# Prompt attention: the order in which selected and window units of a short and a long query tile are interleaved, and the output-bank numbering that goes with it

A Trainium2 kernel in raw Bass, reviewed for correctness before it was run.

## The reference

~~~python
import jax, jax.numpy as jnp
from jax import lax
import numpy as np
D_MODEL = 1024
BATCH = 1
SEQ = 1024
DEPTH = 1
DEC_BATCH = 8
DEC_SEQ = 4
PAST_LEN = 1024
PAGE_SIZE = 128
N_HEADS = 8
HEAD_DIM = 64
N_KV_HEADS = 2
GROUP = N_HEADS // N_KV_HEADS
NSA_WIDTH = N_HEADS * HEAD_DIM
KV_WIDTH = N_KV_HEADS * HEAD_DIM
CMP_LEN = 32
CMP_STRIDE = 16
CMP_HIDDEN = 128
SLC_BLK = 64
TOP_N = 16
WINDOW = 512
Q_BLOCK = 128
ROPE_THETA = 10000.0
ATTN_SCALE = HEAD_DIM ** -0.5
FORCE_BONUS = 1e4
NEG_INF = -1e30
GMLP_WIDTH = 512
GMLP_GROUPS = 8
GMLP_GROUP_DIM = GMLP_WIDTH // GMLP_GROUPS
GMLP_CHUNK = 128
N_MEM = 256
CROSS_HEADS = 4
CROSS_HEAD_DIM = D_MODEL // CROSS_HEADS
CROSS_SCALE = CROSS_HEAD_DIM ** -0.5
D_FF = -(-8 * D_MODEL // (3 * 256)) * 256
NORM_EPS = 1e-6
IN_SIZES = (NSA_WIDTH, KV_WIDTH, KV_WIDTH, KV_WIDTH, KV_WIDTH, KV_WIDTH, KV_WIDTH, N_HEADS * 3,
            GMLP_WIDTH, GMLP_WIDTH, D_MODEL, D_MODEL)
IN_WIDTH = sum(IN_SIZES)
IN_SPLITS = tuple(sum(IN_SIZES[:i + 1]) for i in range(len(IN_SIZES) - 1))
kernel_name = 'nsa_gmlp_hybrid_step'
def rms_norm(x, g):
    xf = x.astype(jnp.float32)
    y = xf * lax.rsqrt(jnp.mean(xf * xf, axis=-1, keepdims=True) + NORM_EPS)
    return (y * g.astype(jnp.float32)).astype(x.dtype)
def layer_norm(x, g, b):
    xf = x.astype(jnp.float32)
    xc = xf - jnp.mean(xf, axis=-1, keepdims=True)
    var = jnp.mean(xc * xc, axis=-1, keepdims=True)
    return (xc * lax.rsqrt(var + NORM_EPS) * g.astype(jnp.float32) + b.astype(jnp.float32)).astype(x.dtype)
def rope(x, pos):
    half = HEAD_DIM // 2
    inv_freq = ROPE_THETA ** (-jnp.arange(half, dtype=jnp.float32) / half)
    ang = pos.astype(jnp.float32)[:, None] * inv_freq[None, :]
    shape = (pos.shape[0],) + (1,) * (x.ndim - 3) + (half,)
    cos, sin = jnp.cos(ang).reshape(shape), jnp.sin(ang).reshape(shape)
    xf = x.astype(jnp.float32)
    x1, x2 = xf[..., :half], xf[..., half:]
    return jnp.concatenate([x1 * cos - x2 * sin, x2 * cos + x1 * sin], axis=-1).astype(x.dtype)
def mixer_inputs(h, w_in, pos):
    B, S, _ = h.shape
    q, kc, vc, ks, vs, kw, vw, gn, u, v, ga, gb = jnp.split(h @ w_in, IN_SPLITS, axis=-1)
    heads = lambda t: t.reshape(B, S, N_KV_HEADS, HEAD_DIM)
    q = rope(q.reshape(B, S, N_KV_HEADS, GROUP, HEAD_DIM), pos)
    gn = jax.nn.sigmoid(gn.reshape(B, S, N_KV_HEADS, GROUP, 3))
    return (q, rope(heads(kc), pos), heads(vc), rope(heads(ks), pos), heads(vs),
            rope(heads(kw), pos), heads(vw), gn, jax.nn.gelu(u), jax.nn.gelu(v), ga, gb)
def masked_softmax(s, mask):
    s = jnp.where(mask, s, NEG_INF)
    e = jnp.where(mask, jnp.exp(s - jnp.max(s, axis=-1, keepdims=True)), 0.0)
    return e / jnp.maximum(jnp.sum(e, axis=-1, keepdims=True), 1e-30)
def attend_shared(q, k, v, mask):
    s = jnp.einsum('bqhgd,bkhd->bhgqk', q, k).astype(jnp.float32) * ATTN_SCALE
    p = masked_softmax(s, mask)
    return jnp.einsum('bhgqk,bkhd->bqhgd', p.astype(v.dtype), v), p
def attend_gathered(q, k, v, mask):
    s = jnp.einsum('bqhgd,bqhkd->bqhgk', q, k).astype(jnp.float32) * ATTN_SCALE
    p = masked_softmax(s, mask[:, :, :, None, :])
    return jnp.einsum('bqhgk,bqhkd->bqhgd', p.astype(v.dtype), v)
def cmp_chunk_proj(rows, w1):
    B, L = rows.shape[:2]
    c = rows.reshape(B, L // CMP_STRIDE, CMP_STRIDE, N_KV_HEADS, HEAD_DIM)
    lead = jnp.einsum('bcshd,sdf->bchf', c, w1[:CMP_STRIDE])
    trail = jnp.einsum('bcshd,sdf->bchf', c, w1[CMP_STRIDE:])
    return lead, trail
def cmp_finish(lead, trail, pe, w1, w2):
    pre = lead[:, :-1] + trail[:, 1:] + jnp.einsum('sd,sdf->f', pe, w1)
    return jnp.einsum('bnhf,fd->bnhd', jax.nn.gelu(pre), w2)
def cmp_to_slc_weights(n_cmp, n_slc):
    cs = jnp.arange(n_cmp)[:, None] * CMP_STRIDE
    ss = jnp.arange(n_slc)[None, :] * SLC_BLK
    shared = jnp.minimum(cs + CMP_LEN, ss + SLC_BLK) - jnp.maximum(cs, ss)
    return jnp.maximum(shared, 0).astype(jnp.float32) / CMP_LEN
def nsa_attend(q, qpos, gn, ck, cv, cend, n_slc, gather_sel, kw, vw, kwpos):
    B, Q = q.shape[:2]
    o_cmp, p_cmp = attend_shared(q, ck, cv, cend[None, :] <= qpos[:, None])
    score = jnp.einsum('bhqn,nm->bqhm', p_cmp.sum(axis=2), cmp_to_slc_weights(ck.shape[1], n_slc))
    blk = jnp.arange(n_slc)
    qblk = (qpos // SLC_BLK)[:, None]
    forced = (blk == 0) | (blk == qblk) | (blk == qblk - 1)
    score = jnp.where((blk <= qblk)[:, None], score + FORCE_BONUS * forced[:, None], NEG_INF)
    _, idx = lax.top_k(score, min(TOP_N, n_slc))
    k_sel, v_sel = gather_sel(idx)
    kpos = (idx[..., None] * SLC_BLK + jnp.arange(SLC_BLK)).reshape(B, Q, N_KV_HEADS, -1)
    o_sel = attend_gathered(q, k_sel, v_sel, kpos <= qpos[None, :, None, None])
    wmask = ((kwpos[None, :] >= 0) & (kwpos[None, :] <= qpos[:, None])
             & (kwpos[None, :] > qpos[:, None] - WINDOW))
    o_win, _ = attend_shared(q, kw, vw, wmask)
    o = gn[..., 0:1] * o_cmp + gn[..., 1:2] * o_sel + gn[..., 2:3] * o_win
    return o.reshape(B, Q, NSA_WIDTH)
def nsa_prompt(q, gn, kc, vc, ks, vs, kw, vw, pe, w1, w2):
    B, S = q.shape[:2]
    ck = cmp_finish(*cmp_chunk_proj(kc, w1[0]), pe[0], w1[0], w2[0])
    cv = cmp_finish(*cmp_chunk_proj(vc, w1[1]), pe[1], w1[1], w2[1])
    cend = jnp.arange(ck.shape[1], dtype=jnp.int32) * CMP_STRIDE + (CMP_LEN - 1)
    n_slc = S // SLC_BLK
    kb = ks.reshape(B, n_slc, SLC_BLK, N_KV_HEADS, HEAD_DIM)
    vb = vs.reshape(B, n_slc, SLC_BLK, N_KV_HEADS, HEAD_DIM)
    bi = jnp.arange(B)[:, None, None, None, None]
    hi = jnp.arange(N_KV_HEADS)[None, None, :, None, None]
    r = jnp.arange(SLC_BLK)
    def gather_sel(idx):
        i5 = idx[..., None]
        shape = idx.shape[:3] + (-1, HEAD_DIM)
        return kb[bi, i5, r, hi].reshape(shape), vb[bi, i5, r, hi].reshape(shape)
    kw_pad = jnp.pad(kw, ((0, 0), (WINDOW, 0), (0, 0), (0, 0)))
    vw_pad = jnp.pad(vw, ((0, 0), (WINDOW, 0), (0, 0), (0, 0)))
    def query_block(q0):
        qpos = q0 + jnp.arange(Q_BLOCK, dtype=jnp.int32)
        take = lambda t, n: lax.dynamic_slice_in_dim(t, q0, n, axis=1)
        kwpos = q0 - WINDOW + jnp.arange(WINDOW + Q_BLOCK, dtype=jnp.int32)
        return nsa_attend(take(q, Q_BLOCK), qpos, take(gn, Q_BLOCK), ck, cv, cend, n_slc, gather_sel,
                          take(kw_pad, WINDOW + Q_BLOCK), take(vw_pad, WINDOW + Q_BLOCK), kwpos)
    o = lax.map(query_block, jnp.arange(0, S, Q_BLOCK, dtype=jnp.int32))
    return jnp.swapaxes(o, 0, 1).reshape(B, S, NSA_WIDTH)
def nsa_sample(l, q, gn, kc, vc, ks, vs, kw, vw, pool_ck, pool_cv, pool_sk, pool_sv,
               page_table, win_k, win_v, pe, w1, w2):
    DB, DS = q.shape[:2]
    past = page_table.shape[1] * PAGE_SIZE
    qpos = past + jnp.arange(DS, dtype=jnp.int32)
    n_new_rows = (DS // CMP_STRIDE) * CMP_STRIDE
    def compressed(pool, new_rows, j):
        rows = pool[l, page_table].reshape(DB, past, N_KV_HEADS, HEAD_DIM)
        lead, trail = cmp_chunk_proj(rows, w1[j])
        if n_new_rows:
            lead_n, trail_n = cmp_chunk_proj(new_rows[:, :n_new_rows], w1[j])
            lead = jnp.concatenate([lead, lead_n], axis=1)
            trail = jnp.concatenate([trail, trail_n], axis=1)
        return cmp_finish(lead, trail, pe[j], w1[j], w2[j])
    ck, cv = compressed(pool_ck, kc, 0), compressed(pool_cv, vc, 1)
    cend = jnp.arange(ck.shape[1], dtype=jnp.int32) * CMP_STRIDE + (CMP_LEN - 1)
    n_past_blk = past // SLC_BLK
    n_slc = -(-(past + DS) // SLC_BLK)
    n_new_blk = n_slc - n_past_blk
    pad = ((0, 0), (0, n_new_blk * SLC_BLK - DS), (0, 0), (0, 0))
    kb_new = jnp.pad(ks, pad).reshape(DB, n_new_blk, SLC_BLK, N_KV_HEADS, HEAD_DIM)
    vb_new = jnp.pad(vs, pad).reshape(DB, n_new_blk, SLC_BLK, N_KV_HEADS, HEAD_DIM)
    bi = jnp.arange(DB)[:, None, None, None, None]
    hi = jnp.arange(N_KV_HEADS)[None, None, :, None, None]
    r = jnp.arange(SLC_BLK)
    def gather_sel(idx):
        i5 = idx[..., None]
        row = jnp.minimum(i5, n_past_blk - 1) * SLC_BLK + r
        phys, off = page_table[bi, row // PAGE_SIZE], row % PAGE_SIZE
        nb = jnp.clip(i5 - n_past_blk, 0, n_new_blk - 1)
        in_past = (i5 < n_past_blk)[..., None]
        shape = idx.shape[:3] + (-1, HEAD_DIM)
        pick = lambda pool, new_blocks: jnp.where(
            in_past, pool[l, phys, off, hi], new_blocks[bi, nb, r, hi]).reshape(shape)
        return pick(pool_sk, kb_new), pick(pool_sv, vb_new)
    kwin = jnp.concatenate([win_k, kw], axis=1)
    vwin = jnp.concatenate([win_v, vw], axis=1)
    wb = win_k.shape[1]
    kwpos = past - wb + jnp.arange(wb + DS, dtype=jnp.int32)
    o = nsa_attend(q, qpos, gn, ck, cv, cend, n_slc, gather_sel, kwin, vwin, kwpos)
    return o, kwin[:, DS:], vwin[:, DS:]
def gmlp_spatial(u, v, ln_g, ln_b, ws, bs):
    B, S, _ = u.shape
    L = min(S, GMLP_CHUNK)
    vn = layer_norm(v, ln_g, ln_b).reshape(B, S // L, L, GMLP_GROUPS, GMLP_GROUP_DIM)
    w = jnp.tril(ws[:, :L, :L])
    s = jnp.einsum('gij,bcjgd->bcigd', w, vn) + bs[:, :L].T[None, None, :, :, None]
    return u * s.reshape(B, S, GMLP_WIDTH)
def merge_branches(o_a, o_b, ga, gb, w_a, w_b, w_out):
    m = jax.nn.sigmoid(ga) * (o_a @ w_a) + jax.nn.sigmoid(gb) * (o_b @ w_b)
    return m @ w_out
def memory_kv(mem, g_mem, w_ck, w_cv):
    B, M, _ = mem.shape
    hm = rms_norm(mem, g_mem)
    return ((hm @ w_ck).reshape(B, M, CROSS_HEADS, CROSS_HEAD_DIM),
            (hm @ w_cv).reshape(B, M, CROSS_HEADS, CROSS_HEAD_DIM))
def cross_attend(h, mk, mv, w_cq, w_co):
    B, S, _ = h.shape
    q = (h @ w_cq).reshape(B, S, CROSS_HEADS, CROSS_HEAD_DIM)
    s = jnp.einsum('bqhd,bmhd->bhqm', q, mk).astype(jnp.float32) * CROSS_SCALE
    p = jax.nn.softmax(s, axis=-1).astype(mv.dtype)
    return jnp.einsum('bhqm,bmhd->bqhd', p, mv).reshape(B, S, D_MODEL) @ w_co
def swiglu(h, w_gate, w_up, w_down):
    return (jax.nn.silu(h @ w_gate) * (h @ w_up)) @ w_down
def setup_inputs(seed: int = 0) -> dict:
    key = jax.random.key(seed)
    keys = iter(jax.random.split(key, 48))
    nrm = lambda shape, scale=1.0: scale * jax.random.normal(next(keys), shape, jnp.float32)
    gain = lambda shape: 1.0 + 0.02 * jax.random.normal(next(keys), shape, jnp.float32)
    n_pages = PAST_LEN // PAGE_SIZE
    n_used = DEC_BATCH * n_pages
    n_pool = n_used + n_used // 4
    wbuf = min(WINDOW, PAST_LEN)
    pool_shape = (DEPTH, n_pool, PAGE_SIZE, N_KV_HEADS, HEAD_DIM)
    win_shape = (DEPTH, DEC_BATCH, wbuf, N_KV_HEADS, HEAD_DIM)
    mem_shape = (DEPTH, DEC_BATCH, N_MEM, CROSS_HEADS, CROSS_HEAD_DIM)
    page_table = jax.random.permutation(next(keys), n_pool)[:n_used].reshape(DEC_BATCH, n_pages).astype(jnp.int32)
    dd = D_MODEL ** -0.5
    return {
        'x_prompt': nrm((BATCH, SEQ, D_MODEL)),
        'x_sample': nrm((DEC_BATCH, DEC_SEQ, D_MODEL)),
        'mem_prompt': nrm((BATCH, N_MEM, D_MODEL)),
        'cache_cmp_k': nrm(pool_shape),
        'cache_cmp_v': nrm(pool_shape),
        'cache_slc_k': nrm(pool_shape),
        'cache_slc_v': nrm(pool_shape),
        'page_table': page_table,
        'state_win_k': nrm(win_shape),
        'state_win_v': nrm(win_shape),
        'cache_mem_k': nrm(mem_shape),
        'cache_mem_v': nrm(mem_shape),
        'g_mix': gain((DEPTH, D_MODEL)),
        'w_in': nrm((DEPTH, D_MODEL, IN_WIDTH), dd),
        'cmp_pe': nrm((DEPTH, 2, CMP_LEN, HEAD_DIM), 0.1),
        'cmp_w1': nrm((DEPTH, 2, CMP_LEN, HEAD_DIM, CMP_HIDDEN), (CMP_LEN * HEAD_DIM) ** -0.5),
        'cmp_w2': nrm((DEPTH, 2, CMP_HIDDEN, HEAD_DIM), CMP_HIDDEN ** -0.5),
        'gmlp_ln_g': gain((DEPTH, GMLP_WIDTH)),
        'gmlp_ln_b': nrm((DEPTH, GMLP_WIDTH), 0.02),
        'gmlp_ws': nrm((DEPTH, GMLP_GROUPS, GMLP_CHUNK, GMLP_CHUNK), GMLP_CHUNK ** -0.5),
        'gmlp_bs': gain((DEPTH, GMLP_GROUPS, GMLP_CHUNK)),
        'w_branch_a': nrm((DEPTH, NSA_WIDTH, D_MODEL), NSA_WIDTH ** -0.5),
        'w_branch_b': nrm((DEPTH, GMLP_WIDTH, D_MODEL), GMLP_WIDTH ** -0.5),
        'w_out': nrm((DEPTH, D_MODEL, D_MODEL), dd),
        'g_cross': gain((DEPTH, D_MODEL)),
        'g_mem': gain((DEPTH, D_MODEL)),
        'w_cq': nrm((DEPTH, D_MODEL, D_MODEL), dd),
        'w_ck': nrm((DEPTH, D_MODEL, D_MODEL), dd),
        'w_cv': nrm((DEPTH, D_MODEL, D_MODEL), dd),
        'w_co': nrm((DEPTH, D_MODEL, D_MODEL), dd),
        'g_ffn': gain((DEPTH, D_MODEL)),
        'w_gate': nrm((DEPTH, D_MODEL, D_FF), dd),
        'w_up': nrm((DEPTH, D_MODEL, D_FF), dd),
        'w_down': nrm((DEPTH, D_FF, D_MODEL), D_FF ** -0.5),
        'g_final': gain((D_MODEL,)),
    }
def reference(x_prompt, x_sample, mem_prompt, cache_cmp_k, cache_cmp_v, cache_slc_k, cache_slc_v,
              page_table, state_win_k, state_win_v, cache_mem_k, cache_mem_v,
              g_mix, w_in, cmp_pe, cmp_w1, cmp_w2, gmlp_ln_g, gmlp_ln_b, gmlp_ws, gmlp_bs,
              w_branch_a, w_branch_b, w_out, g_cross, g_mem, w_cq, w_ck, w_cv, w_co,
              g_ffn, w_gate, w_up, w_down, g_final):
    S, DS = x_prompt.shape[1], x_sample.shape[1]
    pos_p = jnp.arange(S, dtype=jnp.int32)
    pos_s = page_table.shape[1] * PAGE_SIZE + jnp.arange(DS, dtype=jnp.int32)
    wb_p = min(WINDOW, S)
    xp, xs = x_prompt, x_sample
    per_layer = []
    for l in range(DEPTH):
        gm = (gmlp_ln_g[l], gmlp_ln_b[l], gmlp_ws[l], gmlp_bs[l])
        mw = (w_branch_a[l], w_branch_b[l], w_out[l])
        q, kc, vc, ks, vs, kw, vw, gn, u, v, ga, gb = mixer_inputs(rms_norm(xp, g_mix[l]), w_in[l], pos_p)
        o_a = nsa_prompt(q, gn, kc, vc, ks, vs, kw, vw, cmp_pe[l], cmp_w1[l], cmp_w2[l])
        xp = xp + merge_branches(o_a, gmlp_spatial(u, v, *gm), ga, gb, *mw)
        mk, mv = memory_kv(mem_prompt, g_mem[l], w_ck[l], w_cv[l])
        xp = xp + cross_attend(rms_norm(xp, g_cross[l]), mk, mv, w_cq[l], w_co[l])
        xp = xp + swiglu(rms_norm(xp, g_ffn[l]), w_gate[l], w_up[l], w_down[l])
        prompt_new = (kc, vc, ks, vs, kw[:, S - wb_p:], vw[:, S - wb_p:], mk, mv)
        q, kc, vc, ks, vs, kw, vw, gn, u, v, ga, gb = mixer_inputs(rms_norm(xs, g_mix[l]), w_in[l], pos_s)
        o_a, win_k, win_v = nsa_sample(l, q, gn, kc, vc, ks, vs, kw, vw, cache_cmp_k, cache_cmp_v,
                                       cache_slc_k, cache_slc_v, page_table, state_win_k[l], state_win_v[l],
                                       cmp_pe[l], cmp_w1[l], cmp_w2[l])
        xs = xs + merge_branches(o_a, gmlp_spatial(u, v, *gm), ga, gb, *mw)
        xs = xs + cross_attend(rms_norm(xs, g_cross[l]), cache_mem_k[l], cache_mem_v[l], w_cq[l], w_co[l])
        xs = xs + swiglu(rms_norm(xs, g_ffn[l]), w_gate[l], w_up[l], w_down[l])
        per_layer.append(prompt_new + (kc, vc, ks, vs, win_k, win_v, v))
    (ck_p, cv_p, sk_p, sv_p, wk_p, wv_p, mk_p, mv_p,
     ck_s, cv_s, sk_s, sv_s, wk_s, wv_s, gv_s) = [jnp.stack(t) for t in zip(*per_layer)]
    y_prompt = rms_norm(xp, g_final)
    y_sample = rms_norm(xs, g_final)
    return (y_prompt, y_sample, ck_p, cv_p, sk_p, sv_p, wk_p, wv_p, mk_p, mv_p,
            ck_s, cv_s, sk_s, sv_s, wk_s, wv_s, gv_s)
_drawn_inputs = setup_inputs
def setup_inputs(seed=0):
    import zlib
    import numpy as np
    out = dict(_drawn_inputs(seed))
    spreads = {}
    factors = {'cache_cmp_k': 3.877,
     'cache_slc_k': 4.151,
     'cache_slc_v': 3.322,
     'g_mix': 2.729,
     'cmp_pe': 3.177,
     'gmlp_ln_g': 23.188,
     'gmlp_ln_b': 61.63,
     'gmlp_bs': 7.15,
     'g_cross': 29.394,
     'g_mem': 7.79,
     'g_ffn': 3.944,
     'g_final': 22.998}
    for name, (base, spread) in spreads.items():
        noise = np.random.default_rng([zlib.crc32(name.encode()), seed]).standard_normal(out[name].shape)
        drawn = base * np.exp(spread * noise) if base else spread * noise
        out[name] = __import__('jax').numpy.asarray(drawn.astype(out[name].dtype))
    for name, factor in factors.items():
        out[name] = (out[name] * factor).astype(out[name].dtype)
    return out
~~~

## The kernel before

This version passed the check below.

Parts that the change does not touch are left out, as marked.

~~~python
from contextlib import ExitStack, nullcontext
import numpy as np
import concourse.bass as bass
from concourse import mybir
ALU = mybir.AluOpType
ACT = mybir.ActivationFunctionType
F32 = mybir.dt.float32
F32R = mybir.dt.float32r
I32 = mybir.dt.int32
X = mybir.AxisListType.X
P = 128
D = 1024
KD = D // P
NP = 1024
NB = 8
NS = 4
TS = NB * NS
T = NP + TS
NT = NP // P
CH = 3
C = T // CH
HD = 64
G = 4
CMP = 63
SRC = NB + 1
PAIRS = 512
PAGES = 8
N_POOL = 80
WIN = 512
NM = 256
FF = 2816
KF = FF // P
EPS = 1e-6
NEG = -1e30
U_COL = 1304
GN_COL = 1280
GA_COL = 2328
GB_COL = 3352
def consts():
    half = HD // 2
    inv = (np.float32(10000.0) ** (-np.arange(half, dtype=np.float32) / np.float32(half))).astype(np.float32)
    pos = np.concatenate([np.arange(NP), np.tile(NP + np.arange(NS), NB)]).astype(np.float32)
# ... lines 43 to 64 left out
    for j in range(TS):
        for k in range(TS):
            if j // 4 == k // 4 and j % 4 <= k % 4:
                lane[j, :, k] = 1.0
    return {
        "c_ident": np.eye(P, dtype=np.float32),
        "c_cos": np.tile(np.cos(ang), (4, 1)).astype(np.float32),
        "c_sin": sign[:, None] * np.tile(np.sin(ang), (4, 1)).astype(np.float32),
# ... lines 73 to 83 left out
        "c_block": np.tile(np.arange(16, dtype=np.float32), (P, 1)),
# ... lines 85 to 92 left out
class SplitStream:
# ... lines 94 to 148 left out
    def terms(self, pe, s, groups, by_k=None):
        for out, k0, terms in groups:
            for k, (x_hi, x_lo) in enumerate(terms):
                if by_k is not None:
                    pe.wait_ge(by_k[0], by_k[1] + (k0 + k + 1))
# ... lines 154 to 219 left out
CMP_STEPS = [(k, n) for k in range(2) for n in range(2)]
CMP_HALF = [(0, 4), (4, SRC)]
# ... lines 222 to 227 left out
BOTH = 2 * CMP
MEM_SLOTS = 10
class Memory:
    KEY_PIECES = ((0, 1), (1, 2), (2, 4), (4, 8))
# ... lines 232 to 283 left out
class Masks:
    def __init__(self, nc, sem, ctx):
        self.causal, self.hidden = (ctx.enter_context(nc.sbuf_tensor(name, shape, F32, side="right"))
# ... lines 287 to 350 left out
FF_DEPTH = 4
FF_GROUPS = [(f, min(FF_DEPTH, KF - f)) for f in range(0, KF, FF_DEPTH)]
# ... lines 353 to 355 left out
def build(nc, i, o):
    with ExitStack() as top, nc.allow_non_contiguous_dma(reason="small tables"):
        taken = []
        def sem(name):
            taken.append(nc.alloc_semaphore(name))
# ... lines 361 to 365 left out
        def sb(ctx, name, shape, dt=F32):
            return ctx.enter_context(nc.sbuf_tensor(name, shape, dt))
        def sb_right(ctx, name, shape, dt=F32):
            return ctx.enter_context(nc.sbuf_tensor(name, shape, dt, side="right"))
        def banks(ctx, n):
            return [ctx.enter_context(nc.psum_tensor(f"bank{k}_{nc.next_id()}", [P, 512], F32)) for k in range(n)]
# ... lines 372 to 375 left out
        G_MIX, G_CROSS, G_MEM, G_FFN = range(4)
        x_kept = nc.dram_tensor("x_kept", [P, KD * T], F32).ap()
        gate_kept = nc.dram_tensor("gate_kept", [2 * KD, P, T], F32).ap()
        mk_kept = nc.dram_tensor("mk_kept", [P, KD * NM], F32).ap()
        def halved(ctx, name):
            return sb(ctx, f"{name}_hi", [P, KD, T], F32R), sb(ctx, f"{name}_lo", [P, KD, T], F32R)
        with ExitStack() as mid:
# ... lines 383 to 385 left out
            with ExitStack() as mix:
                uv = sb(mix, "uv", [P, 8, T])
                with ExitStack() as early:
                    mem = Memory(sem)
                    with ExitStack() as first:
                        gr = first.enter_context(nc.sbuf_tensor("gr", [P, T], F32, side="right"))
                        xT = first.enter_context(nc.sbuf_tensor("x_first", [P, KD, T], F32, side="right"))
# ... lines 393 to 460 left out
def project(nc, i, sem, sb, banks, xT, x_kept, hi, lo, qk, uv, gr, gate_kept, ident, ones, eps, gains, g, mem):
    w = i["w_in"][0].rearrange("(k p) n -> p k n", p=P)
    KV, UV, GAB, GN = G, G + 6, G + 6 + 8, G + 6 + 8 + 2 * KD
    with ExitStack() as ctx:
# ... lines 465 to 482 left out
        SETS = ((0, 4), (4, NT + 1))
# ... lines 484 to 491 left out
        with nc.Block() as block:
# ... lines 493 to 570 left out
            def _(act):
                for n, name in enumerate(("g_mix", "g_cross", "g_mem", "g_ffn")):
                    act.dma_start(gain_rows[KD * n:KD * (n + 1)], i[name][0].rearrange("(k p) -> k p", p=P)).then_inc(gain_in, 16)
                def square_rows(a):
# ... lines 575 to 687 left out
ROPED = (0, 1, 2, 3, 4, 6, 8)
def rope(nc, i, sem, sb, banks, qk, ident, eps, gain, mem, tables, scratch):
    with ExitStack() as ctx:
# ... lines 691 to 704 left out
        with nc.Block() as block:
# ... lines 706 to 715 left out
            def _(pe):
# ... lines 717 to 724 left out
                def keys(first, count):
                    for x in range(first, first + count):
                        n, k = x // KD, x % KD
                        if x == 0:
                            pe.wait_ge(mem.kept, KD)
                        if k == 0 and n in (0, 1, 2, 4):
                            pe.wait_ge(mem.key_w_in[(0, 1, 2, 4).index(n)], 16)
                        if k == 0 and n >= 4:
                            pe.wait_ge(mem.key_kept, n - 3)
                        last = pe.matmul(mem_ps[n % 4][:, 0:NM], mem.key_weight(n, k), mem.normed[:, k, :],
# ... lines 735 to 750 left out
            def _(pool):
                pool.wait_ge(mem.table_in, 32)
                for u, tile in enumerate(ROPED):
                    if u >= 2:
                        pool.wait_ge(done, u - 1)
                    pool.tensor_tensor(by_cos[:, u % 2], qk[:, tile, :], mem.cos, ALU.mult).then_inc(cos_done, 1)
            @block.vector
            def _(dve):
                dve.wait_ge(mem.table_in, 32)
                for u, tile in enumerate(ROPED):
                    dve.wait_ge(arrived[u % 3], 64 * (u // 3 + 1))
                    dve.tensor_tensor(other[u % 3], other[u % 3], mem.sin, ALU.mult).then_inc(sin_done, 1)
# ... lines 763 to 765 left out
def rows_and_gmlp(nc, i, o, sem, sb, banks, gT, qk, uv, vtok, gates, ident, table, w1, pe_in, mem, mk_kept, tables, rows_out, key_pages, page_in):
    with ExitStack() as ctx:
# ... lines 768 to 787 left out
        for t in range(NT + 1):
            stored[t % 2] += 6 if t >= 4 else 4
            after.append(stored[t % 2])
        def rows(t):
            return P if t < NT else TS
        def at(t):
            return slice(t * P, t * P + rows(t))
        with nc.Block() as block:
# ... lines 796 to 814 left out
            def _(pool):
                for t in range(NT + 1):
                    pool.wait_ge(copied, 2 * t + 2)
                    s = t % 2
                    flat = "t h d -> t (h d)"
                    for n, name in enumerate(("cmp_k", "cmp_v", "slc_k", "slc_v", "win_k", "win_v")):
                        if t < NT:
                            if n >= 4 and t < 4:
                                continue
                            dst = o[f"new_{name}_p"][0, 0].rearrange(flat)
# ... lines 825 to 838 left out
            def _(pe):
# ... lines 840 to 875 left out
                PARTS = range(0, 33, 4)
# ... lines 877 to 982 left out
def compress(nc, i, sem, sb, banks, qk, uv, ck, cv, ident, table, w1, pe_in, masks, key_pages, page_in, rows_out, both):
    with ExitStack() as ctx:
# ... lines 985 to 1002 left out
        for s in range(4):
            first_turn.append(first_turn[s] + len(paged(s)))
        def kept_to(s):
            return sum(len(range(*CMP_HALF[CMP_STEPS[v][1]])) for v in range(s + 1))
# ... lines 1007 to 1009 left out
        with nc.Block() as block:
# ... lines 1011 to 1035 left out
            def _(pe):
# ... lines 1037 to 1049 left out
                    b0, b1 = CMP_HALF[n]
                    pe.wait_ge(gelu_done, 2 * s + 2)
                    if s >= 2:
                        pe.wait_ge(out_kept, s)
                    if k == 0:
                        for h in range(2):
                            last = pe.matmul(ps[6 + n][HD * h:HD * h + HD, 0:(b1 - b0) * CMP], w2[:, 0], hid[:, 0, h, b0 * CMP:b1 * CMP],
                                             start=True, stop=True, skip_group_check=True)
                    else:
                        for b in range(b0, b1):
                            for h in range(2):
                                at = P * ((b - b0) % 4) + HD * h
                                last = pe.matmul(ps[6 + (b - b0) // 4][0:CMP, at:at + HD], hid[:, 1, h, b * CMP:(b + 1) * CMP], w2[:, 1],
                                                 start=True, stop=True, skip_group_check=True)
                    last.then_inc(out_done, 1)
                for n in range(4):
                    turn(0, n)
                for s, (k, n) in enumerate(CMP_STEPS):
                    b0, b1 = CMP_HALF[n]
                    todo = list(range(len(paged(s + 1)))) if s < 3 else []
                    for a in range(2):
                        pe.wait_ge(kept[a], kept_to(s))
                    for h in range(2):
                        if s > 0:
                            pe.wait_ge(gelu_done, 2 * (s - 1) + h + 1)
                        if s == 2 and h == 0:
                            pe.wait_ge(out_kept, 1)
                        for j in range(16):
                            if n == 0 and h == 0:
                                bias = pe.matmul(ps[7 - k][:, 0:1], w1[:, k, j], pe_in[:, k, j:j + 1], start=j == 0, stop=j == 15)
                                if j == 15:
                                    bias.then_inc(bias_sum, 1)
                            last = pe.matmul(ps[4 + h][:, 0:(b1 - b0) * CMP], w1[:, k, j],
                                             pairs[n][:, h, 0:b1 - b0, j % 8, j // 8:j // 8 + CMP], start=j == 0, stop=j == 15)
                            if j == 15:
                                last.then_inc(summed, 1)
                            if j % 4 == 3 and todo:
                                turn(s + 1, todo.pop(0))
                        if h == 0 and s > 0:
                            if s == 1:
                                pe.wait_ge(w2_in, 16)
                            if s >= 2:
                                pe.wait_ge(bias_kept, s - 1)
                            output(s - 1)
                output(3)
            def keep(eng, a, copy, s, which):
                k, n = CMP_STEPS[s]
                for m in which:
                    if s >= 2:
                        eng.wait_ge(summed, 2 * (s - 1))
                    if m < len(paged(s)):
                        q = first_turn[s] + m
                        eng.wait_ge(turned[a], q + 1)
                        src = [ps[2 * a + q % 2][HD * h:HD * h + HD, :].rearrange("p (c j) -> p j c", j=8) for h in range(2)]
                    else:
                        src = [qk[HD * h:HD * h + HD, 4 + k, 0:NP].rearrange("p (c j a) -> p a j c", j=8, a=2)[:, a] for h in range(2)]
                    for h in range(2):
                        last = copy(pairs[n][HD * a:HD * a + HD, h, m], src[h])
                    last.then_inc(kept[a], 1)
            def sources(s):
                return range(*CMP_HALF[CMP_STEPS[s][1]])
            @block.scalar
            def _(act):
                def gelu(s, h):
                    k, n = CMP_STEPS[s]
                    b0, b1 = CMP_HALF[n]
                    act.wait_ge(summed, 2 * s + h + 1)
                    act.activation(hid[:, k, h, b0 * CMP:b1 * CMP], ps[4 + h][:, 0:(b1 - b0) * CMP],
                                   ACT.Gelu_apprx_tanh, bias=pe_sum[:, k:k + 1]).then_inc(gelu_done, 1)
                keep(act, 0, act.copy, 0, range(4))
                rows_out.wait_rows(act)
                for s in range(4):
                    n = len(sources(s + 1)) if s < 3 else 0
                    keep(act, 0, act.copy, s + 1, range(0, min(n, 3))) if n else None
                    if s in (0, 2):
                        act.wait_ge(bias_kept, s // 2 + 1)
                    gelu(s, 0)
                    keep(act, 0, act.copy, s + 1, range(3, n)) if n else None
                    gelu(s, 1)
            @block.vector
            def _(dve):
                def keep_out(s):
                    k, n = CMP_STEPS[s]
                    b0, b1 = CMP_HALF[n]
                    dve.wait_ge(out_done, s + 1)
                    if k == 0:
                        dve.tensor_copy(ck[:, b0:b1, :].rearrange("p b n -> p (b n)"), ps[6 + n][:, 0:(b1 - b0) * CMP]).then_inc(out_kept, 1)
                        return
                    for m in range(b0, b1, 4):
                        e = min(m + 4, b1)
                        dve.tensor_copy(cv[:, m:e, :].rearrange("p b c -> p (b c)"), ps[6 + (m - b0) // 4][0:CMP, 0:(e - m) * P]).then_inc(out_kept, 1)
                keep(dve, 1, dve.tensor_copy, 0, range(4))
                for s in range(4):
                    n = len(sources(s + 1)) if s < 3 else 0
                    keep(dve, 1, dve.tensor_copy, s + 1, range(0, min(n, 3))) if n else None
                    if s in (0, 2):
                        k = s // 2
                        dve.wait_ge(bias_sum, k + 1)
                        dve.tensor_copy(pe_sum[:, k:k + 1], ps[7 - k][:, 0:1]).then_inc(bias_kept, 1)
                    if s > 0:
                        keep_out(s - 1)
                    keep(dve, 1, dve.tensor_copy, s + 1, range(3, n)) if n else None
                keep_out(3)
def attend_prompt(nc, i, o, sem, sb, banks, qk, uv, vtok, gates, both, cv, oT, ident, table, keys, key_in, masks):
    RING = 4
    with ExitStack() as ctx:
        causal, hidden = masks.causal, masks.hidden
        window = sb(ctx, "window", [P, 5 * P])
        cs = sb(ctx, "cs", [P, 2, 8, CMP])
        kept_probs = sb(ctx, "probs", [P, RING - 1, 2, NP])
        probs = [kept_probs[:, 0], kept_probs[:, 1], kept_probs[:, 2], flat(qk[:, 4:6, :])[:, 0:2 * NP].rearrange("p (h c) -> p h c", h=2)]
        turned = flat(uv[:, 4:8, :])[:, 0:32 * P].rearrange("p (u h b c) -> p u h b c", u=2, h=2, b=8)
        c_turned = sb(ctx, "c_turned", [BOTH, 2, G, P])
        low = sb(ctx, "low", [P, 4, 2])
        total = sb(ctx, "total", [P, 4, 2])
        factor = sb(ctx, "factor", [P, 4, 2])
        cmx = sb(ctx, "cmx", [P, 2, 8])
        ctotal = sb(ctx, "ctotal", [P, 2, 8])
        s_banks = banks(ctx, 4)
        tp = banks(ctx, 2)
        out = banks(ctx, 2)
        ck_both, cv_both = both[0], both[1][0:BOTH]
        window_in, cv_in, win_out = sem("window_in"), sem("at_cv_both"), sem("win_out")
        score, lowered, expd, divided, normed, pt, pv, out_kept, chain = (
            sem(f"at_{x}") for x in ("score", "lowered", "exp", "divided", "normed", "pt", "pv", "out_kept", "chain"))
        kept = [sem(f"at_kept{k}") for k in range(2)]
        c_low, c_shift, c_exp, c_factor, c_normed = (sem(f"at_c_{x}") for x in ("low", "shift", "exp", "factor", "normed"))
        units = []
        for short, long in ((0, 7), (1, 6), (2, 5), (3, 4)):
            for g in range(G):
                for t in (short, long):
                    if g == 0:
                        units.append((t, None, "cmp"))
                    units += [(t, g, "sel"), (t, g, "win")]
        plain_before = [sum(x[2] != "cmp" for x in units[:u]) for u in range(len(units))]
        cmp_units = [u for u, x in enumerate(units) if x[2] == "cmp"]
        cmp_no = {units[u][0]: n for n, u in enumerate(cmp_units)}
        first_far = min(u for u, x in enumerate(units) if x[2] == "win" and x[0] >= 4)
        def blocks(u):
            t, _, kind = units[u]
            return G if kind == "cmp" else t + 1 if kind == "sel" else min(t + 1, 5)
        def plain(u):
            return plain_before[u]
        def pair(u):
            return plain_before[u] // 2
        def cmp_user(n):
            t = units[cmp_units[n]][0]
            return max(v for v, x in enumerate(units) if x[0] == t and x[2] == "sel")
        def pieces(u):
            n = blocks(u) * P
            return [(0, 8 * CMP)] if units[u][2] == "cmp" else [(c, min(512, n - c)) for c in range(0, n, 512)]
        def groups(u):
            nb = blocks(u)
            if units[u][2] == "cmp":
                return [(None, 0, G)]
            return [(h, b, min(b + 4, nb)) for h in range(2) for b in range(0, nb, 4)]
        first_piece, first_low, first_group = [0], [0], [0]
        for u in range(len(units)):
            first_piece.append(first_piece[u] + len(pieces(u)))
            first_low.append(first_low[u] + len(pieces(u)) * (1 if units[u][2] == "cmp" else 2))
            first_group.append(first_group[u] + len(groups(u)))
        def lows_to(piece):
            u = max(v for v in range(len(units)) if first_piece[v] <= piece)
            return first_low[u] + (piece + 1 - first_piece[u]) * (1 if units[u][2] == "cmp" else 2)
        with nc.Block() as block:
            @block.sync
            def _(sp):
                sp.dma_start(window[:], i["c_window"]).then_inc(window_in, 16)
                for h in range(2):
                    sp.dma_start(cv_both[CMP * h:CMP * h + CMP, HD * h:HD * h + HD], cv[:, NB, HD * h:HD * h + HD]).then_inc(cv_in, 16)
                for b in range(NB):
                    load_pages(nc, sp, mybir.EngineType.SP, i["cache_slc_k"], i["state_win_k"], table, keys[:, b], key_in[b], b)
                for name, state in (("new_win_k_s", "state_win_k"), ("new_win_v_s", "state_win_v")):
                    sp.dma_start(o[name][0, :, 0:WIN - NS].rearrange("b t h d -> b (t h d)"),
                                 i[state][0, :, NS:WIN].rearrange("b t h d -> b (t h d)")).then_inc(win_out, 16)
                sp.wait_ge(win_out, 32)
            @block.gpsimd
            def _(pool):
                def shift(n):
                    pool.wait_ge(c_low, n + 1)
                    pool.tensor_tensor(cs[:, n % 2], cs[:, n % 2], cmx[:, n % 2].unsqueeze(2).to_broadcast([P, 8, CMP]), ALU.subtract).then_inc(c_shift, 1)
                def norm_cmp(n):
                    pool.wait_ge(c_factor, n + 1)
                    pool.tensor_tensor(cs[:, n % 2], cs[:, n % 2], ctotal[:, n % 2].unsqueeze(2).to_broadcast([P, 8, CMP]), ALU.mult).then_inc(c_normed, 1)
                def norm(u):
                    t, g, kind = units[u]
                    n = blocks(u) * P
                    pool.wait_ge(divided, plain(u) + 1)
                    for h in range(2):
                        j = 3 * (4 * h + g) + (1 if kind == "sel" else 2)
                        pr = probs[u % RING][:, h, 0:n]
                        pool.tensor_scalar(pr, pr, factor[:, u % 4, h:h + 1], gates[:, t, j:j + 1], ALU.mult, ALU.mult).then_inc(normed, 1)
                shift(0)
                norm_cmp(0)
                for u in range(len(units)):
                    if u + 1 < len(units):
                        if units[u + 1][2] == "cmp":
                            norm_cmp(cmp_no[units[u + 1][0]])
                        else:
                            norm(u + 1)
                    if u + 3 < len(units) and units[u + 3][2] == "cmp":
                        shift(cmp_no[units[u + 3][0]])
            @block.tensor
            def _(pe):
                def scores(u):
                    t, g, kind = units[u]
                    qt = slice(t * P, t * P + P)
                    k0 = 0 if kind != "win" else max(t - 4, 0) * P
                    for n, (c, w) in enumerate(pieces(u)):
                        piece = first_piece[u] + n
                        if piece >= 2:
                            pe.wait_ge(lowered, lows_to(piece - 2))
                        s = [s_banks[2 * (piece % 2) + h] for h in range(2)]
                        if kind == "cmp":
                            for gg in range(G):
                                last = pe.matmul(s[0][:, gg * BOTH:(gg + 1) * BOTH], qk[:, gg, qt], ck_both[:], start=True, stop=True)
                        else:
                            tile = 6 if kind == "sel" else 8
                            for h in range(2):
                                at = slice(HD * h, HD * h + HD)
                                last = pe.matmul(s[h][:, 0:w], qk[at, g, qt], qk[at, tile, k0 + c:k0 + c + w], start=True, stop=True,
                                                 tile_position=(HD * h, 0))
                        last.then_inc(score, 1)
                def turn(u, half):
                    t, _, kind = units[u]
                    for n, (h, b0, b1) in enumerate(groups(u)):
                        if n // 2 != half:
                            continue
                        q = first_group[u] + n
                        if kind == "cmp":
                            pe.wait_ge(c_normed, cmp_no[t] + 1)
                        else:
                            pe.wait_ge(normed, 2 * plain(u) + h + 1)
                        if q >= 2:
                            pe.wait_ge(kept[q % 2], q // 2)
                        for b in range(b0, b1):
                            at = slice((b - b0) * P, (b - b0 + 1) * P)
                            if kind == "cmp":
                                src = cs[:, cmp_no[t] % 2, 2 * b:2 * b + 2].rearrange("p h n -> p (h n)")
                                last = pe.transpose(tp[q % 2][0:BOTH, at], src, ident[:])
                            else:
                                last = pe.transpose(tp[q % 2][:, at], probs[u % RING][:, h, b * P:(b + 1) * P], ident[:])
                        last.then_inc(pt, 1)
                def values(u):
                    t, g, kind = units[u]
                    if kind == "cmp":
                        return
                    o_ps = out[pair(u) % 2]
                    for q in range(first_group[u + 1] - 2, first_group[u + 1]):
                        pe.wait_ge(kept[q % 2], q // 2 + 1)
                    if kind == "sel":
                        if u == 1:
                            pe.wait_ge(cv_in, 32)
                        if pair(u) >= 2:
                            pe.wait_ge(out_kept, pair(u) - 1)
                        pe.matmul(o_ps[:, 0:P], cv_both[:], c_turned[:, cmp_no[t] % 2, g], start=True, stop=False, skip_group_check=True)
                    k0 = 0 if kind == "sel" else max(t - 4, 0)
                    for b in range(blocks(u)):
                        for h in range(2):
                            last = pe.matmul(o_ps[HD * h:HD * h + HD, 0:P], vtok[:, k0 + b, int(kind == "win"), HD * h:HD * h + HD],
                                             turned[:, u % 2, h, b], start=False, stop=kind == "win" and b == blocks(u) - 1,
                                             tile_position=(0, HD * h), skip_group_check=True)
                    last.then_inc(pv, 1)
                for u in range(3):
                    scores(u)
                for u in range(len(units)):
                    turn(u, 0)
                    if u + 3 < len(units):
                        scores(u + 3)
                    turn(u, 1)
                    if u > 0:
                        values(u - 1)
                values(len(units) - 1)
            def keep(eng, copy, which, u, half):
                for x, (h, b0, b1) in enumerate(groups(u)):
                    q = first_group[u] + x
                    if q % 2 != which or x // 2 != half:
                        continue
                    eng.wait_ge(pt, q + 1)
                    if units[u][2] == "cmp":
                        n = cmp_no[units[u][0]]
                        if n >= 2:
                            eng.wait_ge(pv, plain(cmp_user(n - 2)) + 1)
                        dst, r = c_turned[:, n % 2], BOTH
                    else:
                        v = u - 2
                        if v >= 0 and units[v][2] != "cmp":
                            eng.wait_ge(pv, plain(v) + 1)
                        elif v >= 1:
# ... lines 1339 to 1342 left out
            def _(act):
                def exp(u):
                    t, _, kind = units[u]
                    if kind == "cmp":
                        act.wait_ge(c_shift, cmp_no[t] + 1)
                        flat_cs = cs[:, cmp_no[t] % 2].rearrange("p h n -> p (h n)")
# ... lines 1349 to 1362 left out
                for u in range(len(units)):
# ... lines 1364 to 1366 left out
                    keep(act, act.copy, 1, u, 1)
                    if u > 0 and units[u - 1][2] == "win":
                        keep_out(u - 1)
                keep_out(len(units) - 1)
            @block.vector
            def _(dve):
                ch = Chain(dve, chain)
                def lower(u, half):
                    t, _, kind = units[u]
                    if half >= len(pieces(u)):
                        return
                    if kind == "cmp":
                        dve.wait_ge(score, first_piece[u] + 1)
                        s = s_banks[2 * (first_piece[u] % 2)]
# ... lines 1381 to 1389 left out
                    n = blocks(u) * P
                    mask = window if kind == "win" and t >= 4 else causal[:, NP - n:NP]
                    if u == first_far:
                        dve.wait_ge(window_in, 16)
# ... lines 1394 to 1403 left out
                def divide(u):
                    t, _, kind = units[u]
                    if kind == "cmp":
                        s = cmp_no[t] % 2
                        dve.wait_ge(c_exp, cmp_no[t] + 1)
# ... lines 1409 to 1429 left out
def attend_sample(nc, i, o, sem, sb, banks, qk, uv, vtok, gates, ck, cv, oT, ident, table, keys, key_in, st, both):
    WIN0, CMP0, SEL0, X0, XN = 0, 516, 583, 512, 71
    W_AT, S_AT = 0, 1020
    CMPC, ROWG, SC0, SC1 = 0, 128, 176, 208
    with ExitStack() as ctx:
# ... lines 1435 to 1458 left out
        wide = ctx.enter_context(nc.psum_tensor("s_wide", [P, 2048], F32))
        tp = banks(ctx, 2)
        out, misc = banks(ctx, 2)
        LOWC, SUMC, INVC, LEAST, PICK = range(5)
        LOW = {"win": 5, "sel": 6}
        SUM = {"win": 7, "sel": 8}
        INV = {"win": 9, "sel": 10}
# ... lines 1466 to 1472 left out
        value_in = [sem(f"sa_value{b}") for b in range(NB)]
        units = [("key", n) for n in range(9)] + [("cmp", 0)] + [("key", n) for n in range(9, 24)]
        units += [("prob", n) for n in range(4)] + [("out", 0)] + [("prob", n) for n in range(4, 8)] + [("out", 1)]
        where = {u: q for q, u in enumerate(units)}
        def load_value(eng, which, b):
            if b >= 4:
                eng.wait_ge(score, 1)
            load_pages(nc, eng, which, i["cache_slc_v"], i["state_win_v"], table, values[b], value_in[b], b)
        with nc.Block() as block:
# ... lines 1482 to 1515 left out
            def _(pe):
                st.start_multiply(pe)
                def turn(kind, n):
# ... lines 1519 to 1522 left out
                    if kind == "key":
                        pe.wait_ge(key_in[n // 3], 16 * 9)
                        for m in range(4):
                            last = pe.transpose(bank[:, m * P:(m + 1) * P], keys[:, n // 3, 4 * (n % 3) + m], ident[:])
                    elif kind == "cmp":
                        pe.wait_ge(c_norm, 1)
                        for grp in range(2):
# ... lines 1530 to 1591 left out
                for n in range(9):
                    turn("key", n)
                turn("cmp", 0)
                turn("key", 9)
                after("cmp", 0)
                for grp in range(2):
                    last = pe.matmul(misc[:, SC0 + 16 * grp:SC0 + 16 * grp + 16], cT[:, grp], shared[:], start=True, stop=True, skip_group_check=True)
# ... lines 1599 to 1613 left out
            def keep(eng, copy, which, wanted):
                for kind, n in wanted:
# ... lines 1616 to 1620 left out
                    if kind == "key":
                        copy(keys[:, n // 3, 4 * (n % 3):4 * (n % 3) + 4].rearrange("p j c -> p (j c)"), src[:]).then_inc(kept[which], 1)
                    elif kind == "cmp":
                        copy(cT[:].rearrange("p g c -> p (g c)"), src[0:CMP, 0:2 * P]).then_inc(kept[which], 1)
                    elif kind == "prob":
# ... lines 1626 to 1639 left out
            def span(kind):
                return {"win": (WIN0, WIN + NS), "sel": (SEL0 - NS, NP + NS)}[kind]
            @block.scalar
            def _(act):
                act.wait_ge(c_low, 1)
                for grp in range(2):
                    act.activation(probs[grp][:, CMP0:CMP0 + CMP], misc[:, CMPC + 64 * grp:CMPC + 64 * grp + CMP], ACT.Exp, bias=one[:, LOWC, grp:grp + 1],
                                   accum_out=one[:, SUMC, grp:grp + 1]).then_inc(c_exp, 1)
                keep(act, act.copy, 1, first + [("cmp", 0)] + second)
                def exp(grp, kind):
                    at, n = span(kind)
                    act.wait_ge(lowered, 3 * grp + (1 if kind == "win" else 3))
                    p = probs[grp][:, at:at + n]
                    act.activation(p, p, ACT.Exp, bias=one[:, LOW[kind], grp:grp + 1], scale=-1.0,
                                   accum_out=one[:, SUM[kind], grp:grp + 1]).then_inc(expd, 1)
                keep(act, act.copy, 1, third[0:4])
                exp(0, "win")
                keep(act, act.copy, 1, third[4:8])
                exp(0, "sel")
                keep(act, act.copy, 1, third[8:12])
                exp(1, "win")
                exp(1, "sel")
                for grp in range(2):
                    keep(act, act.copy, 1, [("prob", n) for n in range(4 * grp, 4 * grp + 4)])
# ... lines 1664 to 1669 left out
            def _(dve):
# ... lines 1671 to 1708 left out
                def lower(grp, part):
# ... lines 1710 to 1714 left out
                    else:
                        dve.wait_ge(lowered, 3 * grp + 2)
                    kind = "win" if part == 0 else "sel"
                    at, src, n, mask = ((WIN0, W_AT, WIN + NS, mask_w[:]), (SEL0 - NS, S_AT, NS + 512, mask_s[grp][:, 0:NS + 512]),
                                        (SEL0 + 512, S_AT + NS + 512, 512, mask_s[grp][:, NS + 512:NS + NP]))[part]
# ... lines 1720 to 1722 left out
                def normalise(grp, kind):
                    at, n = span(kind)
                    dve.wait_ge(expd, 2 * grp + (1 if kind == "win" else 2))
                    ch(dve.reciprocal(one[:, INV[kind], grp:grp + 1], one[:, SUM[kind], grp:grp + 1]))
                    p = probs[grp][:, at:at + n]
                    dve.tensor_scalar(p, p, one[:, INV[kind], grp:grp + 1], gate[:, grp, (2 if kind == "win" else 1):(3 if kind == "win" else 2)],
                                      ALU.mult, ALU.mult).then_inc(normed, 1)
                lower(0, 0)
# ... lines 1731 to 1734 left out
                keep(dve, copy, 0, third[6:12])
                normalise(0, "win")
                normalise(0, "sel")
                for part in range(3):
                    lower(1, part)
                keep(dve, copy, 0, [("prob", n) for n in range(4)])
                normalise(1, "win")
                normalise(1, "sel")
                keep(dve, copy, 0, [("out", 0)])
                keep(dve, copy, 0, [("prob", n) for n in range(4, 8)])
# ... lines 1745 to 1919 left out
def feed_forward(nc, i, o, sem, sb, st, m0, late, xT, qk, ident, eps):
    wd = i["w_down"][0].rearrange("(k p) n -> p k n", p=P)
    with ExitStack() as ctx:
# ... lines 1923 to 1928 left out
        psum = ctx.enter_context(nc.psum_tensor("ff_psum", [P, 4, D], F32))
# ... lines 1930 to 1933 left out
        LAST = [(0, 512), (512, 896), (896, T)]
        HOME = (2, 3, 2, 3, 2, 3, 2, 0, 1)
        TURN_AFTER = {9: 0, 10: 1, 13: 2, 14: 3, 17: 4, 18: 5, 22: 6}
        FINISH_AFTER = {11: 0, 12: 1, 15: 2, 16: 3, 20: 4, 21: 5, 23: 6}
# ... lines 1938 to 1941 left out
        for f, size in FF_GROUPS:
            plan.append((at, at + 2 * size, f, size))
            at += 2 * size + KD
        last_at, last_f, last_size = plan[-1][1:]
# ... lines 1946 to 2099 left out
CSCALE = (D // 4) ** -0.5
MEM_LOADS = [(name, 4 * grp + b) for grp in range(2) for name in ("cache_mem_k", "cache_mem_v") for b in range(4)]
# ... lines 2102 to 2104 left out
def cross_prompt(nc, i, sem, sb, banks, qk, mkT, mv, ident, ring, ring_in, mem_back):
    units = [(t, h) for t in range(NT) for h in range(4)]
    N, AHEAD = len(units), 3
# ... lines 2108 to 2208 left out
def cross_sample(nc, i, sem, sb, banks, qk, ident, ring, ring_in, rows, mkT, st):
    with ExitStack() as ctx:
# ... lines 2211 to 2224 left out
        units += [("out", 0), ("out", 1), ("prob", 1), ("out", 2), ("out", 3)]
        where = {u: q for q, u in enumerate(units)}
        def load_of(name, b):
            return MEM_LOADS.index((name, b))
# ... lines 2229 to 2384 left out
KV = (2, HD)
OUTS = [("y_prompt", (1, NP, D)), ("y_sample", (NB, NS, D)),
# ... lines 2387 to 2394 left out
def kernel(**inputs):
# ... lines 2396 to 2400 left out
    ins = {k: nc.dram_tensor(k, v.shape, mybir.dt.from_np(v.dtype), kind="ExternalInput").ap() for k, v in arrays.items()}
    outs = {n: nc.dram_tensor("out_" + n, s, F32, kind="ExternalOutput").ap() for n, s in OUTS}
# ... lines 2403 to 2406 left out
~~~

## The change

The prompt attention works through units of (query tile, head group, branch), pairing a short query tile with a long one. The change alternates the two tiles inside each branch: both selected units come first, then both window units, with each tile's compressed unit still directly ahead of its first selected unit. A tile's selected and window units are no longer adjacent, so `pair` now comes from a table keyed by (tile, group). The two units keep accumulating into one output bank while the other tile uses the other bank.

~~~diff
--- before.py
+++ after.py
@@ -1176,23 +1176,25 @@
         c_low, c_shift, c_exp, c_factor, c_normed = (sem(f"at_c_{x}") for x in ("low", "shift", "exp", "factor", "normed"))
         units = []
         for short, long in ((0, 7), (1, 6), (2, 5), (3, 4)):
             for g in range(G):
-                for t in (short, long):
-                    if g == 0:
-                        units.append((t, None, "cmp"))
-                    units += [(t, g, "sel"), (t, g, "win")]
+                for kind in ("sel", "win"):
+                    for t in (short, long):
+                        if g == 0 and kind == "sel":
+                            units.append((t, None, "cmp"))
+                        units.append((t, g, kind))
         plain_before = [sum(x[2] != "cmp" for x in units[:u]) for u in range(len(units))]
         cmp_units = [u for u, x in enumerate(units) if x[2] == "cmp"]
         cmp_no = {units[u][0]: n for n, u in enumerate(cmp_units)}
+        pair_of = {x[:2]: n for n, x in enumerate(x for x in units if x[2] == "sel")}
         first_far = min(u for u, x in enumerate(units) if x[2] == "win" and x[0] >= 4)
         def blocks(u):
             t, _, kind = units[u]
             return G if kind == "cmp" else t + 1 if kind == "sel" else min(t + 1, 5)
         def plain(u):
             return plain_before[u]
         def pair(u):
-            return plain_before[u] // 2
+            return pair_of[units[u][:2]]
         def cmp_user(n):
             t = units[cmp_units[n]][0]
             return max(v for v, x in enumerate(units) if x[0] == t and x[2] == "sel")
         def pieces(u):
~~~

## The check

The check is the build for the chip, then a run in the instruction-level simulator with its race detector on. The run must end, and the outputs must be finite and agree with the reference within bounds. The ways it can end:

A. it passes
B. a data race: two accesses to the same memory (SBUF, PSUM or DRAM) that nothing orders, a PSUM bank conflict among them
C. a semaphore race: a wait that different increments can meet, or an increment or clear that is not ordered with a wait and can change what the wait sees
D. deadlock or hang: instructions wait on each other for ever, whether the build finds the cycle, the simulator stops, or the run times out
E. NaN or inf turns up in an output or on the way
F. wrong values: finite, but they differ from the reference by more than the check allows
G. a read of memory that was never written or still holds another tile's data, or an access out of bounds
H. the build refuses the kernel: no space, an operand or instruction that the hardware rules do not allow, or a check of the builder such as low-precision accumulation
I. the chip stops the program with an error

## The review, before the run

The new list begins 0 `cmp`(t=0), 1 `sel`(0), 2 `cmp`(7), 3 `sel`(7), 4 `win`(0), 5 `win`(7), 6 `sel`(0, g=1). Each short/long round has 18 units, so compressed units sit at 0, 2, 18, 20, 36, 38, 54 and 56. Before the change they sat at 0, 3, 18, 21 and so on. Any fixed lookahead must still fit these positions.

**Output banks.** `pair_of` numbers the `sel` units in order, and each `win` finds its own tile and group. Pair 0 uses `out[0]` and pair 1 uses `out[1]`. `sel` opens the bank with `start=True`, and its `win` continues with `start=False`. The other tile's `start=True` falls in the other bank, so it clears no has-written bits here (the Trainium skill's PSUM page makes the cleared region one bank by the written quadrants). Pair 2 waits `out_kept >= 1`. Window units finish in pair order, so that count means pair 0 was evacuated. Safe.

**`turned[:, u % 2]`.** The copies wait on `pv` of unit u-2, or take the `elif v >= 1` branch when u-2 is compressed. For u=4 there is no earlier user. For u=22, units 20 and 18 are compressed and the last user is 16, whose `values` come well before. The branch body is not shown, but waiting for the plain units before v covers it.

**`c_turned`.** `cmp_user(n - 2)` searches for the tile's last `sel`, so it follows the new order. `u == 1` is still the first `sel`, so the `cv_in` wait holds.

**Score banks and counts.** `first_piece`, `first_low`, `first_group` and `plain_before` are all recomputed from `units`. `first_far` is recomputed too.

**Compressed softmax chain: least trust.** For compressed unit n the order is:
- DVE lowers into `cs` and raises `c_low`.
- Pool `shift(n)` raises `c_shift`.
- ACT exp waits `act.wait_ge(c_shift, cmp_no[t] + 1)`.
- DVE divide waits `dve.wait_ge(c_exp, cmp_no[t] + 1)` and leads to `c_factor`.
- Pool `norm_cmp(n)` waits `pool.wait_ge(c_factor, n + 1)` and raises `c_normed`.

Pool issues `shift(0)` and `norm_cmp(0)` explicitly. Every other shift comes from `if u + 3 < len(units) and units[u + 3][2] == "cmp"` with u starting at 0. The loop can therefore issue shifts only for compressed units at index 3 or later.

In the old order the second compressed unit was at index 3, so u=0 issued `shift(1)`. Now it is at index 2, which would need u=-1. `shift(1)` is never issued. Units 18 and 20 get theirs at u=15 and u=17, so only the first round is hit.

Tracing Pool: `shift(0)`, `norm_cmp(0)`, then u=0 gives `norm(1)`, and units[3] is `sel`, so there is no shift. At u=1, `units[2]` is `cmp`, so Pool runs `norm_cmp(1)` and waits `c_factor >= 2`.

That needs DVE's divide of unit 2, which needs `c_exp >= 2`. ACT's exp of unit 2 needs `c_shift >= 2`, but only one shift has been issued. The next shift in Pool's program is `shift(2)` at u=15, behind the blocked wait.

Pool, ACT and DVE therefore wait in a ring. PE stops as well, in `turn(2, 0)` at `c_normed >= 2`. No other visible code raises `c_shift`, and the diff leaves the Pool loop as it was.

**Other failures first?** Before the stall only units 0 and 1 and the early scores and lowerings run. Units 0 and 1 have the same buffers and waits as before. Shapes and allocations are unchanged, so the build has no new reason to refuse the kernel. A difference from the reference cannot surface because the block never ends.

Chances: A 3%, B 2%, C 1%, D 91%, E 0.5%, F 1%, G 1%, H 0.3%, I 0.2%.
Forecast: D

## The result

The version deadlocked.

~~~text
DeadlockException: Deadlock detected!
simulate(): machine quiescent with 32 timeline(s) still parked — deadlock:
  core 0 I-5718: parked on SemWait { wait: SyncWait { sync_type: semaphore, id: 125, ant_name: Some("at_c_factor"), wait_mode: sem_ge_imm, wait_value: Some(2), wait_reg: None }, receive_overhead_ns: 35 }
  core 0 I-5720: parked on DeviceAcquire { device: Engine { engine: Pool, component: WAIT_STAGE }, role: OTHER, parts: DeviceParts { mask: 65535, mode: 0 } }
  core 0 I-5721: parked on DeviceAcquire { device: Engine { engine: Pool, component: WAIT_STAGE }, role: OTHER, parts: DeviceParts { mask: 65535, mode: 0 } }
  core 0 I-5723: parked on DeviceAcquire { device: Engine { engine: Pool, component: WAIT_STAGE }, role: OTHER, parts: DeviceParts { mask: 65535, mode: 0 } }
  core 0 I-5724: parked on DeviceAcquire { device: Engine { engine: Pool, component: WAIT_STAGE }, role: OTHER, parts: DeviceParts { mask: 65535, mode: 0 } }
  core 0 I-5726: parked on DeviceAcquire { device: Engine { engine: Pool, component: WAIT_STAGE }, role: OTHER, parts: DeviceParts { mask: 65535, mode: 0 } }
  core 0 I-5727: parked on DeviceAcquire { device: Engine { engine: Pool, component: WAIT_STAGE }, role: OTHER, parts: DeviceParts { mask: 65535, mode: 0 } }
  core 0 I-5729: parked on DeviceAcquire { device: Engine { engine: Pool, component: WAIT_STAGE }, role: OTHER, parts: DeviceParts { mask: 65535, mode: 0 } }
  core 0 I-5730: parked on DeviceAcquire { device: Engine { engine: Pool, component: WAIT_STAGE }, role: OTHER, parts: DeviceParts { mask: 65535, mode: 0 } }
  core 0 I-5736: parked on DeviceAcquire { device: Engine { engine: Pool, component: ISSUE_QUEUE }, role: OTHER, parts: DeviceParts { mask: 65535, mode: 0 } }
  core 0 I-5965: parked on SemWait { wait: SyncWait { sync_type: semaphore, id: 126, ant_name: Some("at_c_normed"), wait_mode: sem_ge_imm, wait_value: Some(2), wait_reg: None }, receive_overhead_ns: 12 }
  core 0 I-7946: parked on SemWait { wait: SyncWait { sync_type: semaphore, id: 123, ant_name: Some("at_c_shift"), wait_mode: sem_ge_imm, wait_value: Some(2), wait_reg: None }, receive_overhead_ns: 8 }
  core 0 I-7948: parked on DeviceAcquire { device: Engine { engine: Activation, component: WAIT_STAGE }, role: OTHER, parts: DeviceParts { mask: 65535, mode: 0 } }
  core 0 I-7950: parked on DeviceAcquire { device: Engine { engine: Activation, component: WAIT_STAGE }, role: OTHER, parts: DeviceParts { mask: 65535, mode: 0 } }
  core 0 I-7952: parked on DeviceAcquire { device: E
~~~

## The repair

A later version passed the same check. Against the failing version:

~~~diff
--- before.py
+++ after.py
@@ -1170,24 +1170,21 @@
         out = banks(ctx, 2)
         ck_both, cv_both = both[0], both[1][0:BOTH]
         window_in, cv_in, win_out = sem("window_in"), sem("at_cv_both"), sem("win_out")
         score, lowered, expd, divided, normed, pt, pv, out_kept, chain = (
             sem(f"at_{x}") for x in ("score", "lowered", "exp", "divided", "normed", "pt", "pv", "out_kept", "chain"))
         kept = [sem(f"at_kept{k}") for k in range(2)]
         c_low, c_shift, c_exp, c_factor, c_normed = (sem(f"at_c_{x}") for x in ("low", "shift", "exp", "factor", "normed"))
         units = []
         for short, long in ((0, 7), (1, 6), (2, 5), (3, 4)):
-            for g in range(G):
-                for kind in ("sel", "win"):
-                    for t in (short, long):
-                        if g == 0 and kind == "sel":
-                            units.append((t, None, "cmp"))
-                        units.append((t, g, kind))
+            for t in (short, long):
+                units += [(t, None, "cmp"), (t, 0, "sel"), (t, 0, "win")]
+            units += [(t, g, kind) for g in range(1, G) for kind in ("sel", "win") for t in (short, long)]
         plain_before = [sum(x[2] != "cmp" for x in units[:u]) for u in range(len(units))]
         cmp_units = [u for u, x in enumerate(units) if x[2] == "cmp"]
         cmp_no = {units[u][0]: n for n, u in enumerate(cmp_units)}
         pair_of = {x[:2]: n for n, x in enumerate(x for x in units if x[2] == "sel")}
         first_far = min(u for u, x in enumerate(units) if x[2] == "win" and x[0] >= 4)
         def blocks(u):
             t, _, kind = units[u]
             return G if kind == "cmp" else t + 1 if kind == "sel" else min(t + 1, 5)
         def plain(u):
~~~

## Why

**The fault.** The Pool program issues the subtraction for a compressed unit three units ahead. Apart from the explicit `shift(0)`, it does so only through `if u + 3 < len(units) and units[u + 3][2] == "cmp":`, with `u` starting at 0. The loop can therefore reach only compressed units at index 3 or later. Unit 0 has its own explicit `shift(0)`; indices 1 and 2 have nothing.

The old order was cmp, sel, win, cmp, so the second compressed unit stood at index 3 and trip 0 issued `shift(1)`. The new loops give cmp(0), sel(0), cmp(7), sel(7). The second compressed unit now stands at index 2, and no trip issues `shift(1)`. Later rounds begin at 18, 36 and 54, with second compressed units at 20, 38 and 56, and all of those are reached. Pool emits seven shifts for eight compressed units.

**How the message comes about.** In Pool's order:
- `shift(0)` and `norm_cmp(0)` come first.
- Trip 0 runs `norm(1)`, and `units[3]` is a `sel`, so there is no shift.
- Trip 1 finds `units[2]` compressed and calls `norm_cmp(1)`, whose `pool.wait_ge(c_factor, n + 1)` asks for 2.

The tool shows that wait parked: `at_c_factor` with value 2, and Pool instructions queued behind it.

The second factor comes after the DVE's `dve.wait_ge(c_exp, cmp_no[t] + 1)` for unit 2, which asks for 2. That exponential is ACT's, and it first executes `act.wait_ge(c_shift, cmp_no[t] + 1)`, also 2. The tool shows `at_c_shift` parked at 2, with Activation instructions behind it.

Only `shift(0)` has raised `c_shift`. The next shift in Pool's code is `shift(2)` in trip 15, after the parked wait. PE is caught as a consequence: `turn` on unit 2 waits for `c_normed` at 2, which `norm_cmp(1)` would raise, and that wait is in the message too.

**The repair.** The line `units += [(t, None, "cmp"), (t, 0, "sel"), (t, 0, "win")]` restores the old order for group 0. The list begins cmp, sel, win, cmp, and compressed units stand at 0, 3, 18, 21, 36, 39, 54 and 57. Trip 0 then issues `shift(1)`, and the matching `norm_cmp(1)` comes in trip 2. All eight shifts are emitted, each before its normalisation. This cures the fault, because the missing instruction now exists.

The line for `range(1, G)` keeps the alternation of branches and tiles in the other groups. It contains no compressed unit and has no part in removing the hang. `pair_of` is unchanged and still needed: with units 6 and 7 both `sel`, the old `plain_before[u] // 2` would give 2 for both.

The Pool loop still relies on no compressed unit standing at index 1 or 2. An alternative would keep the failing order and issue `shift(1)` explicitly before the loop (not run).

**Not settled.** The message is cut off, so the DVE's own parked wait is not visible, and the line that raises `c_factor` is left out above. Whether the failing order would give right results once `shift(1)` was supplied was not run.

## On a chip

It would hang on a chip as well, because Pool's instruction stream holds no `shift(1)` and ACT's wait for a second `c_shift` comes before anything that could let Pool go on. This rests on the code and on the Trainium skill's page "Debugging Trainium Hangs", which names unsatisfiable semaphore waits as a cause of hangs; no chip run is shown.

## The review in hindsight

The review was right in letter and cause. The deciding step was to write the new list out with indices and hold it against the fixed distance `u + 3` in Pool: "Now it is at index 2, which would need u=-1. `shift(1)` is never issued." It then followed Pool's program to `norm_cmp(1)` and named the waits on `c_factor`, `c_exp`, `c_shift` and `c_normed`, all at 2. The visible part of the message shows three of them, `c_factor`, `c_shift` and `c_normed`, with that value; the `c_exp` wait is not in it.

It also noticed that the tables computed from `units` are recomputed while the lookahead stays fixed, and the fault lay in the lookahead. That DVE raises `c_factor` was taken from the visible wait in `divide`, since the raising line is left out; the result agrees with it.

## What to carry to other kernels

When a change reorders a work list that software-pipelined loops walk, write out the new indices of each special unit and compare them with every literal lookahead such as `u + 3`. A lookahead `u + k` in a loop starting at 0 never reaches indices 0 to k-1, so the prologue must cover any special unit there. Count the calls emitted per engine against the units that wait for them: seven shifts for eight compressed units shows the hang without a run. Tables derived from the list are recomputed after a reorder, though a formula over them can still assume the old order, as `plain_before[u] // 2` did; constants and hand-written prologues stay as they were.
